# First-sweep down-projection operand sums: one column sum moved from the vector engine to an accumulating Pool-queue DMA

A Trainium2 kernel in raw Bass, reviewed for correctness before it was run.

## The reference

~~~python
import math
import jax, jax.numpy as jnp
from jax import lax
import numpy as np
D_MODEL = 1024
BATCH = 1
SEQ = 512
DEPTH = 1
HGRN_HEADS = 4
HGRN_DK = 128
HGRN_DV = 128
HGRN_WIDTH = HGRN_HEADS * HGRN_DV
HGRN_CHUNK = 64
ATT_HEADS = 8
ATT_DH = 64
ATT_WIDTH = ATT_HEADS * ATT_DH
IDX_HEADS = 8
IDX_DIM = 64
TOPK_MAX = 256
Q_BLOCK = 128
N_BUCKETS = 32
MAX_DISTANCE = 128
MIX_WIDTH = HGRN_WIDTH + ATT_WIDTH
FFN_HIDDEN = -(-8 * D_MODEL // (3 * 256)) * 256
EPS = 1e-6
PROJ_SIZES = (HGRN_HEADS * HGRN_DK,
              HGRN_HEADS * HGRN_DK,
              HGRN_WIDTH,
              HGRN_WIDTH,
              ATT_WIDTH,
              ATT_WIDTH,
              ATT_WIDTH,
              IDX_HEADS * IDX_DIM,
              IDX_DIM,
              IDX_HEADS)
PROJ_TOTAL = sum(PROJ_SIZES)
PROJ_SPLITS = tuple(int(v) for v in np.cumsum(PROJ_SIZES)[:-1])
kernel_name = "hymba_hgrn2_dsa_sandwich_block"
def rmsnorm(x, gain):
    xf = x.astype(jnp.float32)
    xf = xf * lax.rsqrt(jnp.mean(xf * xf, axis=-1, keepdims=True) + EPS)
    return (xf * gain.astype(jnp.float32)).astype(x.dtype)
def hgrn2_mixer(q, f_logit, i, g, lb, gnorm):
    B, S, _ = q.shape
    C = HGRN_CHUNK
    nc = S // C
    f32 = jnp.float32
    qf = jax.nn.silu(q.astype(f32))
    f = lb + (1.0 - lb) * jax.nn.sigmoid(f_logit.astype(f32))
    log_f = jnp.log(f)
    kf = 1.0 - f
    vf = i.astype(f32)
    def to_chunks(t, d):
        return t.reshape(B, nc, C, HGRN_HEADS, d).transpose(1, 0, 3, 2, 4)
    xs = (to_chunks(qf, HGRN_DK), to_chunks(kf, HGRN_DK),
          to_chunks(vf, HGRN_DV), to_chunks(log_f, HGRN_DK))
    causal = jnp.tril(jnp.ones((C, C), dtype=bool))[None, None, :, :, None]
    def step(state, chunk):
        qb, kb, vb, gb = chunk
        b = jnp.cumsum(gb, axis=2)
        diff = b[:, :, :, None, :] - b[:, :, None, :, :]
        decay = jnp.exp(jnp.where(causal, diff, -jnp.inf))
        scores = jnp.einsum('bhtk,bhtsk,bhsk->bhts', qb, decay, kb)
        o = (jnp.einsum('bhts,bhsv->bhtv', scores, vb)
             + jnp.einsum('bhtk,bhkv->bhtv', qb * jnp.exp(b), state))
        b_last = b[:, :, -1:, :]
        new_state = (jnp.exp(b_last[:, :, 0, :])[..., None] * state
                     + jnp.einsum('bhsk,bhsv->bhkv', kb * jnp.exp(b_last - b), vb))
        return new_state, o
    s0 = jnp.zeros((B, HGRN_HEADS, HGRN_DK, HGRN_DV), f32)
    _, o = lax.scan(step, s0, xs)
    o = o.transpose(1, 0, 3, 2, 4).reshape(B, S, HGRN_HEADS, HGRN_DV)
    o = rmsnorm(o, gnorm).reshape(B, S, HGRN_WIDTH)
    return (o * jax.nn.silu(g.astype(f32))).astype(q.dtype)
def t5_bucket(n):
    n = jnp.maximum(n, 0)
    max_exact = N_BUCKETS // 2
    nf = jnp.maximum(n, 1).astype(jnp.float32)
    large = max_exact + (jnp.log(nf / max_exact) / math.log(MAX_DISTANCE / max_exact)
                         * (N_BUCKETS - max_exact)).astype(jnp.int32)
    large = jnp.minimum(large, N_BUCKETS - 1)
    return jnp.where(n < max_exact, n, large)
def dsa_mixer(q, k, v, q_idx, k_idx, w_idx, rel_bias):
    B, S = q.shape[0], q.shape[1]
    top = min(TOPK_MAX, S // 4)
    nb = S // Q_BLOCK
    f32 = jnp.float32
    scale = ATT_DH ** -0.5
    k_idx32 = k_idx.astype(f32) * (IDX_DIM ** -0.5)
    w32 = w_idx.astype(f32) * (IDX_HEADS ** -0.5)
    bias_tab = rel_bias.astype(f32)
    key_pos = jnp.arange(S, dtype=jnp.int32)
    gather = jax.vmap(lambda src, idx: src[idx])
    def blocks(t):
        return t.reshape((B, nb, Q_BLOCK) + t.shape[2:]).swapaxes(0, 1)
    def one_block(xs):
        qb, qib, wb, blk = xs
        qpos = blk * Q_BLOCK + jnp.arange(Q_BLOCK, dtype=jnp.int32)
        causal = key_pos[None, :] <= qpos[:, None]
        dots = jnp.einsum('bqhd,bsd->bqhs', qib.astype(f32), k_idx32)
        score = jnp.einsum('bqh,bqhs->bqs', wb, jax.nn.relu(dots))
        score = jnp.where(causal[None], score, -jnp.inf)
        _, sel = lax.top_k(score, top)
        k_sel = gather(k, sel)
        v_sel = gather(v, sel)
        dist = qpos[None, :, None] - sel
        bias = bias_tab[t5_bucket(dist)]
        logits = (jnp.einsum('bqhd,bqkhd->bqhk', qb, k_sel).astype(f32) * scale
                  + bias.transpose(0, 1, 3, 2))
        logits = jnp.where((dist >= 0)[:, :, None, :], logits, -jnp.inf)
        p = jax.nn.softmax(logits, axis=-1)
        return jnp.einsum('bqhk,bqkhd->bqhd', p.astype(v.dtype), v_sel)
    out = lax.map(one_block, (blocks(q), blocks(q_idx), blocks(w32),
                              jnp.arange(nb, dtype=jnp.int32)))
    return out.swapaxes(0, 1).reshape(B, S, ATT_WIDTH)
def setup_inputs(seed: int = 0) -> dict:
    key = jax.random.key(seed)
    ks = jax.random.split(key, 14)
    f32 = jnp.float32
    n = lambda k, shape, s: jax.random.normal(k, shape, f32) * s
    return {
        "x": n(ks[0], (BATCH, SEQ, D_MODEL), 1.0),
        "w_in": n(ks[1], (DEPTH, D_MODEL, PROJ_TOTAL), D_MODEL ** -0.5),
        "lb_logits": n(ks[2], (DEPTH + 1, HGRN_HEADS * HGRN_DK), 0.5),
        "hgrn_gnorm": 1.0 + n(ks[3], (DEPTH, HGRN_DV), 0.1),
        "rel_bias": n(ks[4], (N_BUCKETS, ATT_HEADS), 0.5),
        "w_o": n(ks[5], (DEPTH, MIX_WIDTH, D_MODEL), MIX_WIDTH ** -0.5),
        "norm_pre_mix": 1.0 + n(ks[6], (DEPTH, D_MODEL), 0.1),
        "norm_post_mix": 1.0 + n(ks[7], (DEPTH, D_MODEL), 0.1),
        "norm_pre_ffn": 1.0 + n(ks[8], (DEPTH, D_MODEL), 0.1),
        "norm_post_ffn": 1.0 + n(ks[9], (DEPTH, D_MODEL), 0.1),
        "w_gate": n(ks[10], (DEPTH, D_MODEL, FFN_HIDDEN), D_MODEL ** -0.5),
        "w_up": n(ks[11], (DEPTH, D_MODEL, FFN_HIDDEN), D_MODEL ** -0.5),
        "w_down": n(ks[12], (DEPTH, FFN_HIDDEN, D_MODEL), FFN_HIDDEN ** -0.5),
    }
def reference(x, w_in, lb_logits, hgrn_gnorm, rel_bias, w_o, norm_pre_mix, norm_post_mix,
              norm_pre_ffn, norm_post_ffn, w_gate, w_up, w_down):
    B, S, _ = x.shape
    lb_all = jnp.cumsum(jax.nn.softmax(lb_logits.astype(jnp.float32), axis=0), axis=0)
    for l in range(DEPTH):
        h = rmsnorm(x, norm_pre_mix[l])
        proj = jnp.einsum('bsd,de->bse', h, w_in[l])
        hq, hf, hi, hg, aq, ak, av, iq, ik, iw = jnp.split(proj, PROJ_SPLITS, axis=-1)
        y_a = hgrn2_mixer(hq, hf, hi, hg, lb_all[l], hgrn_gnorm[l])
        y_b = dsa_mixer(aq.reshape(B, S, ATT_HEADS, ATT_DH),
                        ak.reshape(B, S, ATT_HEADS, ATT_DH),
                        av.reshape(B, S, ATT_HEADS, ATT_DH),
                        iq.reshape(B, S, IDX_HEADS, IDX_DIM), ik, iw, rel_bias)
        y = jnp.einsum('bse,ed->bsd', jnp.concatenate([y_a, y_b.astype(y_a.dtype)], axis=-1), w_o[l])
        x = x + rmsnorm(y, norm_post_mix[l])
        h = rmsnorm(x, norm_pre_ffn[l])
        ff = jax.nn.silu(jnp.einsum('bsd,df->bsf', h, w_gate[l])) * jnp.einsum('bsd,df->bsf', h, w_up[l])
        ff = jnp.einsum('bsf,fd->bsd', ff, w_down[l])
        x = x + rmsnorm(ff, norm_post_ffn[l])
    return x
_drawn_inputs = setup_inputs
def setup_inputs(seed=0):
    import zlib
    import numpy as np
    out = dict(_drawn_inputs(seed))
    spreads = {}
    factors = {}
    for name, (base, spread) in spreads.items():
        noise = np.random.default_rng([zlib.crc32(name.encode()), seed]).standard_normal(out[name].shape)
        drawn = base * np.exp(spread * noise) if base else spread * noise
        out[name] = __import__('jax').numpy.asarray(drawn.astype(out[name].dtype))
    for name, factor in factors.items():
        out[name] = (out[name] * factor).astype(out[name].dtype)
    return out
~~~

## The kernel before

This version passed the check below.

Parts that the change does not touch are left out, as marked.

~~~python
from contextlib import ExitStack
import numpy as np
import concourse.bass as bass
from concourse import mybir
P = 128
F32 = mybir.dt.float32
F32R = mybir.dt.float32r
U32 = mybir.dt.uint32
ALU = mybir.AluOpType
ACT = mybir.ActivationFunctionType
HEADS_A, DK = 4, 128
HEADS_B, DH = 8, 64
TOPK_MAX = 256
N_BUCKETS, MAX_DISTANCE = 32, 128
EPS = 1e-6
FUTURE = -2.0e38
TAKEN = -3.0e38
CLOSED = 1.0e30
def bucket_onehot(seq):
    exact = N_BUCKETS // 2
    n = np.maximum(seq - 1 - np.arange(seq + P), 0)
    large = exact + (np.log(np.maximum(n, 1) / exact) / np.log(MAX_DISTANCE / exact)
# ... lines 23 to 25 left out
def hymba_layer(nc, x, w_in, lb_logits, hgrn_gnorm, rel_bias, w_o, norm_pre_mix, norm_post_mix,
                norm_pre_ffn, norm_post_ffn, w_gate, w_up, w_down, onehot, out):
    _, S, D = x.shape
    F = w_gate.shape[2]
    TB = S // P
    KT = D // P
    FT = F // P
    W = HEADS_A * DK
    TOP = min(TOPK_MAX, S // 4)
    assert (S, D, W, TB, KT, FT, TOP) == (512, 1024, 512, 4, 8, 22, 128)
    CH = KT * 256
    x_d, out_d = x[0], out[0]
    wi, wo, wg, wu, wd = w_in[0], w_o[0], w_gate[0], w_up[0], w_down[0]
    NEAR = 2 * P
    grow = nc.dram_tensor("bias_row", [HEADS_B, S + P], F32, kind="Internal").ap()
    vscr = nc.dram_tensor("odd_v_rows", [TB // 2, P, W], F32, kind="Internal").ap()
    vmir = nc.dram_tensor("odd_v_rows_mirror", [TB // 2, P, W], F32, kind="Internal").ap()
    x2_d = nc.dram_tensor("x2_aside", [P, TB * D], F32, kind="Internal").ap()
    gscr = nc.dram_tensor("bias_by_distance", [HEADS_B, P, NEAR + P], F32, kind="Internal").ap()
    SEG = {"f": W, "q": 0, "i": 2 * W, "g": 3 * W, "aq": 4 * W, "ak": 5 * W, "av": 6 * W, "iq": 7 * W}
    chunks = [("iq", 0), ("iq", 1), ("ikw", 0)]
    chunks += [(s, c) for s in ("f", "q", "i", "av", "g", "aq", "ak") for c in range(2)]
    J_WO = len(chunks)
    chunks += [("wo", c) for c in range(KT // 2)]
    J_FF = len(chunks)
    for c in range(FT // 2):
        chunks += [("gate", c), ("up", c)]
    J_DN = len(chunks)
    chunks += [("down", c) for c in range(FT // 2)]
    NCH = len(chunks)
    IKW = DH + HEADS_B
# ... lines 57 to 63 left out
    LEVELS = [1, 2, 4, 8, 16, 32, 64]
    G_L0 = first_group["i"] + 1
    LEVEL_AT = {G_L0 + l: l for l in range(len(LEVELS))}
    G_DIAG = G_L0 - 1
    G_ENDS, G_KEYS, G_STATE, G_REC, G_YNORM, G_YTURN, G_YGATE = (G_L0 + len(LEVELS) + n for n in (0, 1, 2, 3, 4, 8, 9))
    AHEAD = 3
    G_TOPK = first_group["f"] + 2
    UNITS = TB * HEADS_B
    DOTS = (TB - 1) * HEADS_B
    TURN_LAG, PV_LAG = 3, 5
    unit_order = [(0, h) for h in range(HEADS_B - 2)] + [(1, h) for h in range(5)] + [(0, HEADS_B - 2), (0, HEADS_B - 1)]
    unit_order += [(1, h) for h in range(5, HEADS_B)] + [(b, h) for b in range(2, TB) for h in range(HEADS_B)]
    LAST_KEYS = unit_order.index((0, HEADS_B - 2))
    BESIDE = {len(groups) - 2: (4, range(4)), len(groups) - 1: (3, range(4, 9))}
    COPY_FIRST = (LAST_KEYS - 2, LAST_KEYS)
    SB = [j for j in range(J_FF + 4, J_DN)]
    NS = len(SB)
    S_HI = CH + 3 * 512
    S_BANKS = ((4, 5, 6), (1, 2, 3))
    Y_A_AT = {23 + 2 * h: h for h in range(HEADS_A)}
    TURN_BANK = (4, 6, 4, 2)
    NB = 9
    STEPS = [("one", c) for c in range(NB)] + [("all", NB)] + [("two", c) for c in range(NB)]
    STEPS += [("all", c) for c in range(NB + 1, FT // 2)]
    ND = len(STEPS)
    MID = NB
    with ExitStack() as ctx:
        def sb(name, shape, dt=F32):
            return ctx.enter_context(nc.sbuf_tensor(name, shape, dt))
        def sem(name):
            return ctx.enter_context(nc.semaphore(name))
        PS = ctx.enter_context(nc.psum_tensor("PS", [P, 8, 512], F32))
        with ExitStack() as low:
            hT_f = low.enter_context(nc.sbuf_tensor("hT_f", [P, 2 * KT * S], F32))
        hT_hi = sb("hT_hi", [P, KT, S], F32R)
        hT_lo = sb("hT_lo", [P, KT, S], F32R)
        with ExitStack() as low:
            W_f = low.enter_context(nc.sbuf_tensor("W_f", [P, 6, CH], F32))
        with ExitStack() as low:
            W_r = low.enter_context(nc.sbuf_tensor("W_r", [P, 6, CH], F32R))
# ... lines 104 to 108 left out
        A1 = low.enter_context(nc.sbuf_tensor("A1", [P, N1], F32))
        low.close()
        with ExitStack() as low:
            low.enter_context(nc.sbuf_tensor("A1_front", [P, 6144], F32))
            QK = low.enter_context(nc.sbuf_tensor("QK", [P, 3, HEADS_B, S], F32R))
        with ExitStack() as low:
            low.enter_context(nc.sbuf_tensor("A1_most", [P, 18432], F32))
            w_x = low.enter_context(nc.sbuf_tensor("w_x", [P, 2, CH], F32R))
# ... lines 117 to 119 left out
        with ExitStack() as low:
            A2_r = low.enter_context(nc.sbuf_tensor("A2_r", [P, N2], F32R))
        A2 = sb("A2", [P, N2])
        with ExitStack() as low:
            ah0 = low.enter_context(nc.sbuf_tensor("ah0", [P, 1024], F32R))
# ... lines 125 to 145 left out
        QS, QX, KS = QK[:, 0], QK[:, 1], QK[:, 2]
        gT, ya, av = a1(0, 2048), a1(2048, 2048), a1(4096, 2048)
        ROW = 96
        gain_row, gain_in_last, pick_last, iwT = A1[ROW:ROW + 1, 4096:5120], A1[0:ROW + 1, 4096:5120], A1[0:ROW + 1, 6144:6144 + P], a1(5120, 512)
        V = a1(6144, 2048)
        Z = [a1(8192, 2048), a1(10240, 2048)]
        A = a1(19456, 2048)
# ... lines 153 to 158 left out
        DOT_BANK = (4, 5, 7)
        BM = [a1(18432, 512), a1(18944, 512), a1(3072, 512)]
        QK_BANK = (7, 1, 0)
        Pb = [a1(19456 + 512 * i, 512) for i in range(4)]
        PT = [a1(21504 + 512 * i, 512) for i in range(2)]
# ... lines 164 to 168 left out
        DECAY = {1: bT}
# ... lines 170 to 180 left out
        SC = {1: A2[:, 6144:6400], 2: A2[:, 6400:6784], 3: A2[:, 6784:7296]}
# ... lines 182 to 184 left out
        T_HI = {1: s_t[:, 0, :], 2: s_t[:, 1, :], 3: w_lo[:, 1, 0:1024], 4: A2_r[:, 5888:6912]}
        T_LO = {1: s_t[:, 2, :], 2: s_t[:, 3, :], 3: w_lo[:, 1, 1024:2048], 4: A2_r[:, 6912:7936]}
        T_RAW = {1: a1(20480, 1024), 2: a1(21504, 1024), 3: a1(2048, 1024), 4: A2[:, 6912:7936]}
        RING = (0, 1, 4)
        SUMS = (3, 2)
# ... lines 190 to 205 left out
        STACKED = [g for g in range(len(groups)) if groups[g][1] in ("iq", "ikw", "aq", "ak")]
# ... lines 207 to 267 left out
        s_key = sem("seventh_head_keys")
        s_yb = sem("attention_y_normed")
        s_ybt = sem("attention_yT_psum")
        s_yha = sem("recurrent_yT_hi_ready")
        s_yla = sem("recurrent_yT_lo_ready")
        s_yhi = sem("attention_yT_hi_ready")
        s_ylo = sem("attention_yT_lo_ready")
        s_mid = sem("x_and_gains_landed")
        s_wo = sem("mix_out_psum")
        s_x2 = sem("x2_ready")
        s_gu = sem("gate_up_psum")
        s_fs = sem("gate_sigmoid")
        s_si = sem("gate_silu")
        s_fr = sem("ff_raw_ready")
        s_fhi = sem("ff_hi_ready")
        s_flo = sem("ff_lo_ready")
        s_xs = sem("early_rows_joined")
        s_t4 = sem("row_sums_ready")
        s_thi = sem("row_sums_hi")
        s_tlo = sem("row_sums_lo")
        s_raw3 = [sem(f"block_raw_landed{i}") for i in range(3)]
        s_sum = sem("block_sums_ready")
        s_wh = [sem("first_columns_hi"), sem("block_sums_hi"), sem("last_columns_hi")]
        s_wl = [sem("first_columns_lo"), sem("block_sums_lo"), sem("last_columns_lo")]
        s_prod = sem("block_products")
        s_seed = sem("block_products_passed_on")
        s_gu2 = sem("block_results")
        s_p7 = sem("seventh_product_psum")
        s_p7s = sem("seventh_product_sbuf")
        s_cut = sem("last_columns_joined")
        s_free = sem("block_results_taken")
        s_x2s = sem("x2_set_aside")
        s_x2r = sem("x2_back")
        s_row = sem("ff_row_sums_ready")
        s_dw = [sem(f"down_raw_landed{i}") for i in range(4)]
        s_dsum = sem("down_sums_ready")
        s_dhi = sem("down_hi_ready")
        s_dlo = sem("down_lo_ready")
        s_step = sem("down_step_done")
        s_acc = sem("first_sweep_products")
        s_u = sem("first_sweep_copied")
        s_join = sem("first_sweep_joined")
        s_go = sem("gain_out_landed")
        s_dn = sem("down_psum")
        s_fin = sem("final_ready")
        s_out = sem("out_stored")
        def hb(t, h):
            return t[:, h * S:(h + 1) * S]
        def block_done(i):
            if not 0 <= i - PV_LAG < UNITS:
                return None
            b, h = unit_order[i - PV_LAG]
            return b if h == HEADS_B - 1 and b < TB - 1 else None
        def qk_bank(i):
            return 6 if i % 3 == 2 and i <= LAST_KEYS else QK_BANK[i % 3]
        def ended(b):
            return unit_order.index((b, HEADS_B - 1)) + 1
        def indexer_beside(g):
            n = (g - first_group["f"]) * KT - 6
            return range(min(max(n, 0), DOTS), min(max(n + KT, 0), DOTS))
        def level_bank(l, p):
            return 4 + 2 * (l % 2) + p
        def last_of_chunk(g):
            return g + 1 == len(groups) or groups[g + 1][0] != groups[g][0]
        def evacuated(eng, g):
            eng.wait_ge(s_ev[g % 4], g // 4 + 1)
        NORMS = [("in", t) for t in range(TB)] + [("hgrn", 0)]
        for t in range(TB):
            NORMS += [("mix", t), ("ffn", t)]
        NORMS += [("out", t) for t in range(TB)]
        def norm(kind, t):
            return NORMS.index((kind, t)) + 1
        def turned_to_sbuf(eng, u, copy):
# ... lines 341 to 352 left out
        def raw_src(j):
# ... lines 354 to 356 left out
            if kind in ("wo", "down"):
                src = wo if kind == "wo" else wd
                return src[c * 2 * P:(c + 1) * 2 * P, :].rearrange("(k p) n -> p k n", p=P)
            if kind in ("i", "av"):
# ... lines 361 to 364 left out
        J_IKW = 2
# ... lines 366 to 376 left out
        W_SLOT = {J_FF - 1: 2, J_FF: 0, J_FF + 1: 1, J_FF + 2: 3, J_FF + 3: 0}
# ... lines 378 to 395 left out
        WL = (0, 3, 2, 4)
        def step_raw(d):
            return W_f[:, WL[d % 4], :]
        def step_lo(d):
# ... lines 400 to 417 left out
        def pieces(t):
            return t.rearrange("p (k n) -> p k n", n=256)
        def down_landed(eng, d):
            eng.wait_ge(s_dw[d % 4], sum(32 if STEPS[e][0] == "one" else 16 for e in range(d % 4, d + 1, 4)))
        def steps_done(eng, n):
            if n == NB:
                eng.wait_ge(s_acc, 4)
            else:
                eng.wait_ge(s_step, n - (n > NB))
        def sums_before(d):
            return sum(STEPS[e][0] != "all" for e in range(d + 1))
        def block_raw(n):
            return ring3(n).rearrange("p (k c) -> p k c", k=KT)
# ... lines 431 to 469 left out
        def _(sp):
# ... lines 471 to 487 left out
            for n, j in enumerate(range(J_FF + 4, J_DN)):
# ... lines 489 to 492 left out
                else:
                    sp.wait_ge(s_gu2, 2 * (n - 2))
                sp.dma_start(view(ring3(n), j), raw_src(j)).then_inc(s_raw3[n % 3], 16)
            for d, (kind, c) in enumerate(STEPS):
                if d == 0:
                    sp.wait_ge(s_gu2, 2 * (NS - 2))
                elif d < 3:
                    sp.wait_ge(s_prod, 3 * (NS - 2 + d))
                elif d == 3:
                    sp.wait_ge(s_gu2, 2 * NS)
                else:
                    steps_done(sp, d - 3)
                x, y = [wd[(2 * c + k) * P:(2 * c + k + 1) * P, :] for k in range(2)]
                if kind == "one":
                    sp.dma_start(step_raw(d)[:, 0:D], x).then_inc(s_dw[d % 4], 16)
                    sp.dma_start(step_raw(d)[:, D:D + 512], y[:, 512:D]).then_inc(s_dw[d % 4], 16)
                elif kind == "two":
                    sp.dma_start(step_raw(d)[:, 0:D], y).then_inc(s_dw[d % 4], 16)
                else:
                    sp.dma_start(view(step_raw(d), J_DN + c), raw_src(J_DN + c)).then_inc(s_dw[d % 4], 16)
            for t in range(TB):
                for half in range(2):
# ... lines 515 to 519 left out
        def _(pool):
            n_chain = [0]
            def link(ins):
                n_chain[0] += 1
                ins.then_inc(s_pool, 1)
# ... lines 525 to 527 left out
            def inv_root(col, n, width):
                link(pool.tensor_scalar(ms[:, col:col + n], ss[:, col:col + n], 1.0 / width, EPS, ALU.mult, ALU.add))
                pool.tensor_tensor(rstd[:, col:col + n], ms[:, col:col + n], mhalf[:, 0:n], ALU.pow).then_inc(s_rs, 1)
            link(pool.memset(ident[:, :], 0.0))
            pool.affine_select(out=ident[:, :], in_=ident[:, :], compare_op=ALU.not_equal, fill=1.0, base=0,
                               pattern=[[-1, P]], channel_multiplier=1).then_inc(s_const, 1)
            link(pool.memset(mhalf[:, :], -0.5))
            for t in range(2):
                pool.wait_ge(s_ss, norm("in", t))
# ... lines 537 to 540 left out
            for t in range(2, TB):
                pool.wait_ge(s_ss, norm("in", t))
                inv_of(t)
            link(pool.memset(lmask[:, :, :, :], 1.0))
            for l, z in enumerate(LEVELS):
                for e, (first, step) in enumerate(((0, 1), (P - 1, -1))):
                    v = lmask[:, l, e, :].rearrange("p (n z) -> p n z", z=z)
                    link(pool.affine_select(out=v, in_=v, compare_op=ALU.is_ge, fill=0.0, base=first,
                                            pattern=[[-2 * z, 64 // z], [0, z]], channel_multiplier=step))
                    link(pool.affine_select(out=v, in_=v, compare_op=ALU.is_ge, fill=0.0, base=z - 1 - first,
                                            pattern=[[2 * z, 64 // z], [0, z]], channel_multiplier=-step))
            link(pool.memset(mirror[:, :], 0.0))
            link(pool.affine_select(out=mirror[:, :], in_=mirror[:, :], compare_op=ALU.not_equal, fill=1.0, base=1 - P,
                                    pattern=[[1, P]], channel_multiplier=1))
            link(pool.memset(M0[:, :], 0.0))
            pool.affine_select(out=M0[:, :], in_=M0[:, :], compare_op=ALU.is_ge, fill=CLOSED, base=0,
                               pattern=[[-1, P]], channel_multiplier=1).then_inc(s_const, 1)
# ... lines 558 to 581 left out
            pool.wait_ge(s_far, 16)
            pool.tensor_copy(Bh[:, :, 0:S - NEAR], far[:, :].unsqueeze(2).to_broadcast([P, HEADS_B, S - NEAR])
                             ).then_inc(s_bfar, 1)
            pool.wait_ge(s_adv, 2)
            for a, gain in enumerate((norm_post_mix, norm_pre_ffn)):
                pool.dma_start(gain_mid[:, a, :], gain[0, :].partition_broadcast(P)).then_inc(s_mid, 16)
            pool.wait_ge(s_ss, norm("hgrn", 0))
            inv_root(16, 16, DK)
            pool.wait_ge(s_rs, norm("hgrn", 0))
            for h in range(HEADS_B):
                evacuated(pool, first_group["aq"] + h // 2)
                pool.tensor_copy(QX[0:DH, h, :], QS[DH:P, h, :].bitcast(F32)).then_inc(s_qx, 1)
                pool.wait_ge(s_qx, h + 1)
            pool.wait_ge(s_bh, 16 * HEADS_B)
            pool.wait_ge(s_bfar, 1)
            for u in range(UNITS):
                b, h = unit_order[u]
                n = (b + 1) * P
                if h == 0 and b:
                    pool.wait_ge(s_mask, b)
                if u == 2:
                    pool.wait_ge(s_yt, TB)
                if u >= 3:
                    pool.wait_ge(s_nm, u - 2)
                M = M0[:, :] if b == 0 else SC[b]
                pool.tensor_tensor(BM[u % 3][:, 0:n], M, Bh[:, h, (TB - 1 - b) * P:S], ALU.subtract).then_inc(s_bm, 1)
            pool.wait_ge(s_bm, UNITS)
            for t in range(TB):
                pool.dma_start(x2[:, t, :], x_d[t * P:(t + 1) * P, :]).then_inc(s_mid, 16)
            for k in range(TB):
                pool.wait_ge(s_ss, norm("mix", k))
                inv_of(4 + k)
                pool.wait_ge(s_ss, norm("ffn", k))
                inv_of(8 + k)
            pool.wait_ge(s_x2, TB)
            pool.dma_start(x2_d, A2[:, 0:TB * D]).then_inc(s_x2s, 16)
            pool.wait_ge(s_gu2, 2 * NS)
            pool.dma_start(gain_out, norm_post_ffn[0, :].partition_broadcast(P)).then_inc(s_go, 16)
            pool.wait_ge(s_x2s, 16)
            steps_done(pool, NB)
            pool.dma_start(A2[:, 0:TB * D], x2_d).then_inc(s_x2r, 16)
            for t in range(TB):
                pool.wait_ge(s_ss, norm("out", t))
                inv_of(12 + t)
        @block.scalar
        def _(act):
            def split(j):
                raw_landed(act, j)
                slot_free(act, j)
                act.activation(w_split(j)[0], raw_view(j), ACT.Copy).then_inc(s_hi, 1)
            def turn_hi(n, banks, t):
                act.wait_ge(s_hps, n + 1)
                act.activation(hT_hi[:, :, t * P:(t + 1) * P],
                               PS[:, banks:banks + 2, :].rearrange("p a (k t) -> p (a k) t", t=P),
                               ACT.Copy).then_inc(s_hhi, 1)
            act.dma_start(gain_row, norm_pre_mix).then_inc(s_gin, 16)
            def square_in(t):
                act.wait_ge(s_x[t], 16)
                if t:
                    act.wait_ge(s_sq, t)
                act.activation(ya[:, 0:D], xin[:, t, :], ACT.Square, accum_out=ss[:, t:t + 1]).then_inc(s_sq, 1)
                act.wait_ge(s_sq, t + 1)
                act.activation(ms[:, t:t + 1], ss[:, t:t + 1], ACT.Copy, scale=1.0 / D, bias=EPS).then_inc(s_ss, 1)
            def split_first_rest():
                raw_landed(act, 0)
                act.activation(w_split(0)[0][:, 4:8, :], raw_view(0)[:, 4:8, :], ACT.Copy).then_inc(s_hi, 1)
            square_in(0)
            square_in(1)
            turn_hi(0, TURN_BANK[0], 0)
            turn_hi(1, TURN_BANK[1], 1)
            square_in(2)
            square_in(3)
            split_first_rest()
# ... lines 655 to 840 left out
            def columns_of_step_hi(d):
                kind, c = STEPS[d]
                if kind == "all":
                    down_landed(act, d)
                else:
                    act.wait_ge(s_dsum, sums_before(d))
                if kind == "one":
                    if c == 4:
                        act.wait_ge(s_gu2, 2 * NS)
                    act.activation(kept(c), pieces(step_raw(d)[:, 1536:2048]), ACT.Copy)
                if d < 2:
                    act.wait_ge(s_gu2, 2 * (NS - 1))
                elif d == 2:
                    act.wait_ge(s_prod, 3 * NS)
                else:
                    steps_done(act, d - 2)
                n = 1536 if kind == "two" else CH
                act.activation(step_hi(d)[:, 0:n], step_raw(d)[:, 0:n], ACT.Copy).then_inc(s_dhi, 1)
            def rows_of_step_hi(d):
                kind, c = STEPS[d]
                if d == 1:
                    act.wait_ge(s_p7, NS)
                elif d == 2:
                    act.wait_ge(s_prod, 3 * NS)
                elif d >= 3:
                    steps_done(act, d - 2)
# ... lines 867 to 889 left out
            last_hi(0)
            for n in range(NS):
                if n:
                    pass_on(n - 1, 2)
                if n + 1 < NS:
                    first_hi(n + 1)
                else:
# ... lines 897 to 901 left out
                pass_on(n, 0)
                if n + 1 < NS:
                    sums_to_hi(n + 1)
                else:
                    columns_of_step_hi(0)
                if n % 2:
                    act.wait_ge(s_cut, n)
                    act.wait_ge(s_gu2, 2 * n)
                    if n > 1:
                        act.wait_ge(s_fr, n + 3)
# ... lines 912 to 914 left out
                if n + 1 < NS:
                    if n:
                        act.wait_ge(s_gu2, 2 * n)
                    last_hi(n + 1)
                act.wait_ge(s_p7, n + 1)
# ... lines 920 to 954 left out
        def _(dve):
            n_chain = [0]
            def link(ins):
                n_chain[0] += 1
                ins.then_inc(s_dve, 1)
# ... lines 960 to 1042 left out
            def later_states():
                dve.wait_ge(s_T, len(LEVELS))
                dve.wait_ge(s_st0, 1)
                for c in range(1, TB - 1):
                    dve.wait_ge(s_kv, c + 1)
                    for h in range(HEADS_A):
                        own = slice(h * P, (h + 1) * P)
                        o = dve.scalar_tensor_tensor(out=St[:, c, own], in0=St[:, c - 1, own], scalar=eB[:, h, c:c + 1],
                                                     in1=PS[:, 4 + c, own], op0=ALU.mult, op1=ALU.add)
                    o.then_inc(s_st, 1)
                    dve.wait_ge(s_st, c)
# ... lines 1054 to 1126 left out
            def y_norm_b(b):
                u = slice(8 * b, 8 * b + 8)
                dve.wait_ge(s_ex, ended(b))
                link(dve.reciprocal(rs[:, u], sm[:, u]))
                dve.wait_ge(s_pv, ended(b))
                if b >= 2:
# ... lines 1133 to 1136 left out
            def attend(i):
                if i < UNITS:
# ... lines 1139 to 1143 left out
                    dve.tensor_tensor_reduce(Pb[i % 4][:, 0:n], PS[:, qk_bank(i), 0:n], BM[i % 3][:, 0:n], 1.0,
                                             3.4e38, ALU.add, ALU.min, nm[:, i:i + 1]).then_inc(s_nm, 1)
                if (i - TURN_LAG) % 2 == 1 and TURN_LAG <= i < UNITS + TURN_LAG:
                    turned_to_sbuf(dve, i - TURN_LAG, dve.tensor_copy)
# ... lines 1148 to 1155 left out
            for g, (j, kind, _, m) in enumerate(groups):
# ... lines 1157 to 1166 left out
                for u in indexer_beside(g):
# ... lines 1168 to 1177 left out
                    else:
                        dve.wait_ge(s_sc, u)
                        o = dve.scalar_tensor_tensor(out=SC[b], in0=rl[u % 3][:, 0:n], scalar=iw[:, b, h:h + 1],
                                                     in1=SC[b], op0=ALU.mult, op1=ALU.add)
                    o.then_inc(s_sc, 1)
                if j + 2 == AHEAD and last_of_chunk(g):
# ... lines 1184 to 1201 left out
                if g == first_group["q"] - 1:
                    for h in range(HEADS_A):
                        evacuated(dve, first_group["f"] + h)
                        o = dve.tensor_scalar(hb(bT, h), hb(kT, h), lbw[:, 5, h:h + 1], lbw[:, 4, h:h + 1],
                                              ALU.mult, ALU.add)
                    link(o)
                    for e in range(2):
                        o = dve.tensor_scalar(chunks_of(kT, e), in_row_order(bT, e), -1.0, 1.0, ALU.mult, ALU.add)
                    o.then_inc(s_f, 1)
                if g == G_STATE:
# ... lines 1212 to 1229 left out
            def add_mix(k):
                dve.wait_ge(s_ss, norm("mix", k))
                link(dve.tensor_tensor(scr[k], PS[:, 2 * k:2 * k + 2, :].rearrange("p a n -> p (a n)"),
                                       gain_mid[:, 0, :], ALU.mult))
                dve.wait_ge(s_rs, norm("mix", k))
                dve.scalar_tensor_tensor(out=x2[:, k, :], in0=scr[k], scalar=rstd[:, 4 + k:5 + k],
                                         in1=x2[:, k, :], op0=ALU.mult, op1=ALU.add).then_inc(s_x2, 1)
            def norm_x2(k):
                dve.wait_ge(s_rs, norm("ffn", k))
# ... lines 1239 to 1254 left out
            dve.tensor_tensor(xsum, hT_hi[:, :, 0:S // 2].bitcast(F32), hT_lo[:, :, 0:S // 2].bitcast(F32),
                              ALU.add).then_inc(s_xs, 1)
            turn_lo(TB + 3, 6, 3)
            def silu(f, bank):
# ... lines 1259 to 1270 left out
            def row_sums():
                r1, r2, r4 = [tiles_of(T_RAW[i]) for i in (1, 2, 4)]
                dve.wait_ge(s_xs, 1)
                link(dve.tensor_tensor(r1, late_rows(0), early(0), ALU.subtract))
                dve.tensor_tensor(r2, late_rows(1), r1, ALU.subtract).then_inc(s_t4, 1)
                dve.wait_ge(s_t4, 1)
# ... lines 1277 to 1281 left out
            def block_sums(n):
# ... lines 1283 to 1289 left out
                own = sums_raw(n)
                link(dve.tensor_tensor(own[:, 0:2], corner, w[:, 0:4, P:2 * P].unsqueeze(1).to_broadcast([P, 2, 4, P]),
                                       ALU.add))
                dve.tensor_tensor(own[:, 2], own[:, 1], w[:, 0:4, 0:P], ALU.add).then_inc(s_sum, 1)
                dve.wait_ge(s_sum, 2 * n + 1)
                dve.tensor_tensor(w[:, 0:4, P:2 * P], own[:, 2], w[:, 4:8, 0:P], ALU.add).then_inc(s_sum, 1)
            def columns_lo(n, i):
                dve.wait_ge(s_wh[2 if i else 0], n + 1)
# ... lines 1298 to 1302 left out
            def sums_lo(n):
                dve.wait_ge(s_wh[1], n + 1)
                dve.tensor_tensor(sums_lo_of(n), sums_raw(n), sums_hi(n).bitcast(F32), ALU.subtract).then_inc(s_wl[1], 1)
            def cut(n):
                dve.wait_ge(s_gu2, 2 * n + 1)
                dve.wait_ge(s_p7s, n + 1)
                if n and n % 2 == 0:
                    dve.wait_ge(s_fr, n + 4)
                dve.tensor_tensor(halves(mixed), results_of(n)[1], shared.unsqueeze(1).to_broadcast([P, 2, 256]),
                                  ALU.subtract).then_inc(s_cut, 1)
                dve.wait_ge(s_cut, n + 1)
            def take(n):
                first = results_of(n)[0]
                if n % 2 == 0:
                    dve.wait_ge(s_fs, n + 5)
                    link(dve.tensor_tensor(halves(sig[0]), first, halves(sig[0]), ALU.mult))
                    dve.wait_ge(s_fs, n + 6)
                    dve.tensor_tensor(sig[1], mixed, sig[1], ALU.mult).then_inc(s_free, 1)
                    dve.wait_ge(s_free, n // 2 + 1)
                else:
                    dve.wait_ge(s_gu2, 2 * n + 2)
                    dve.tensor_tensor(halves(fraw[n + 3]), first, halves(sig[0]), ALU.mult).then_inc(s_fr, 1)
                    dve.tensor_tensor(fraw[n + 4], mixed, sig[1], ALU.mult).then_inc(s_fr, 1)
            def ff_row_sums(c):
                if c == 0:
                    dve.wait_ge(s_x2s, 16)
                dve.wait_ge(s_fr, FT if c == NB - 1 else 2 * c + 2)
                p = pair_raw(c)
                own = pieces(row_sums_of(A2, c))
                link(dve.tensor_tensor(own, p[:, 0:2][:, ::-1], p[:, 1:4:2][:, ::-1], ALU.subtract))
                dve.tensor_tensor(p[:, 1], own[:, 0], p[:, 0], ALU.subtract).then_inc(s_row, 1)
            def step_sums(d):
                kind, c = STEPS[d]
                down_landed(dve, d)
                q = step_raw(d).rearrange("p (q n) -> p q n", q=4)
                if kind == "one":
                    link(dve.tensor_tensor(q[:, 2], q[:, 2], q[:, 1], ALU.add))
                    dve.tensor_tensor(q[:, 1], q[:, 0], q[:, 1], ALU.add)
                    dve.tensor_tensor(q[:, 3], q[:, 2], q[:, 0], ALU.add).then_inc(s_dsum, 1)
                else:
                    p = pair_raw(c)
                    dve.tensor_tensor(pieces(q[:, 2]), kept(c), pieces(q[:, 0]), ALU.add)
                    dve.tensor_tensor(p[:, 1], p[:, 1], p[:, 2], ALU.add).then_inc(s_dsum, 1)
            def columns_of_step_lo(d):
                n = 1536 if STEPS[d][0] == "two" else CH
                dve.wait_ge(s_dhi, d + 1)
                dve.tensor_tensor(step_lo(d)[:, 0:n], step_raw(d)[:, 0:n], step_hi(d)[:, 0:n].bitcast(F32),
                                  ALU.subtract).then_inc(s_dlo, 1)
            def rows_of_step_lo(d):
                kind, c = STEPS[d]
                hi = rows_hi(d).bitcast(F32)
                dve.wait_ge(s_fhi, d + 1)
                if kind == "one":
                    dve.tensor_tensor(row_sums_of(A2_r, c), row_sums_of(A2, c), hi[:, 0:512], ALU.subtract)
                    dve.tensor_tensor(rows_lo(d), a1(2 * c * S, S), hi[:, 512:1024], ALU.subtract).then_inc(s_flo, 1)
                elif kind == "two":
                    dve.tensor_tensor(pair_lo(c)[:, 256:1024], a1(2 * c * S + 256, 768), hi[:, 0:768],
                                      ALU.subtract).then_inc(s_flo, 1)
                else:
                    dve.tensor_tensor(pair_lo(c), a1(2 * c * S, 2 * S), hi, ALU.subtract).then_inc(s_flo, 1)
            def join_first_sweep():
                one, three = [[x[:, 512 * t:512 * (t + 1)] for t in range(2)] for x in (first_sum, third_sum)]
                dve.wait_ge(s_acc, 2)
                for t in range(2):
                    dve.wait_ge(s_u, t + 1)
                    dve.tensor_tensor(one[t], PS[:, 1 + 2 * t, :], one[t], ALU.add).then_inc(s_join, 1)
                dve.wait_ge(s_acc, 3)
                for t in range(2):
                    dve.wait_ge(s_join, t + 1)
                    dve.tensor_tensor(PS[:, 4 + 2 * t, :], PS[:, 4 + 2 * t, :], one[t], ALU.add).then_inc(s_join, 1)
                dve.wait_ge(s_acc, 4)
                for t in range(2):
                    dve.tensor_tensor(PS[:, 1 + 2 * t, :], PS[:, 5 + 2 * t, :], one[t], ALU.subtract).then_inc(s_join, 1)
                for t in range(2):
# ... lines 1377 to 1397 left out
            ff_mul(3, S_BANKS[1][2])
            for n in range(NS):
                if n + 1 < NS:
                    block_sums(n + 1)
                if n:
                    cut(n - 1)
                if n + 1 < NS:
                    columns_lo(n + 1, 0)
                    sums_lo(n + 1)
# ... lines 1407 to 1409 left out
                if n:
                    take(n - 1)
                if n + 1 < NS:
                    columns_lo(n + 1, 1)
                if n % 2 == 0 and n // 2 < NB - 1:
                    ff_row_sums(n // 2)
                if n + 2 == NS:
                    step_sums(0)
                    rows_of_step_lo(0)
            columns_of_step_lo(1)
            rows_of_step_lo(1)
            cut(NS - 1)
            take(NS - 1)
            step_sums(2)
            for d in range(2, MID):
# ... lines 1425 to 1428 left out
                if d == 4:
                    ff_row_sums(NB - 1)
            rows_of_step_lo(MID)
            columns_of_step_lo(MID)
            step_sums(MID + 1)
            join_first_sweep()
            for d in range(MID + 1, ND):
                if d + 1 < ND and STEPS[d + 1][0] == "two":
                    step_sums(d + 1)
                columns_of_step_lo(d)
# ... lines 1439 to 1441 left out
            for t in range(TB):
                o = fin[:, t % 2, D:2 * D]
                if t < TB - 1:
                    dve.wait_ge(s_ss, norm("out", t))
                    link(dve.tensor_tensor(o, PS[:, 2 * t:2 * t + 2, :].rearrange("p a n -> p (a n)"), gain_out,
                                           ALU.mult))
                else:
                    for half in range(2):
                        c = slice(half * 512, (half + 1) * 512)
                        dve.wait_ge(s_sqh, 2 * half + 1)
                        link(dve.tensor_tensor(o[:, c], PS[:, 2 * t + half, :], gain_out[:, c], ALU.mult))
                dve.wait_ge(s_rs, norm("out", t))
                for half in range(2):
                    c = slice(half * 512, (half + 1) * 512)
                    dve.scalar_tensor_tensor(out=x2[:, t, c], in0=o[:, c], scalar=rstd[:, 12 + t:13 + t],
                                             in1=x2[:, t, c], op0=ALU.mult, op1=ALU.add).then_inc(s_fin, 1)
        @block.tensor
        def _(pe):
# ... lines 1460 to 1746 left out
            GATE_UP_BANKS = {J_FF: (0, 1), J_FF + 1: (2, 3), J_FF + 2: S_BANKS[0][1:], J_FF + 3: S_BANKS[1][1:]}
# ... lines 1748 to 1777 left out
            for n in range(NS):
# ... lines 1779 to 1784 left out
                if n:
                    pe.wait_ge(s_wl[2], n)
                    pe.wait_ge(s_seed, 3 * n)
                    block_product(n - 1, 4).then_inc(s_gu2, 1)
                    block_product(n - 1, 3).then_inc(s_gu2, 1)
                pe.wait_ge(s_wl[1], n + 1)
                pe.wait_ge(s_seed, 3 * n + 1)
# ... lines 1792 to 1826 left out
            step_ready(0)
            pe.wait_ge(s_free, NS // 2)
            step_product(0, 7, True)
            pe.wait_ge(s_wl[2], NS)
            pe.wait_ge(s_seed, 3 * NS)
            block_product(NS - 1, 4).then_inc(s_gu2, 1)
            block_product(NS - 1, 3).then_inc(s_gu2, 1)
            step_product(0, 5, True)
            step_product(0, 1, True, (0,))
# ... lines 1836 to 1844 left out
            for i in (1, 6, 7, 5):
                step_product(NB - 1, i).then_inc(s_acc, 1)
            step_ready(MID)
            for half, wait, n in ((0, s_u, 0), (1, s_join, 4)):
# ... lines 1849 to 1870 left out
_INS = ['x', 'w_in', 'lb_logits', 'hgrn_gnorm', 'rel_bias', 'w_o', 'norm_pre_mix', 'norm_post_mix',
        'norm_pre_ffn', 'norm_post_ffn', 'w_gate', 'w_up', 'w_down']
_OUTS = [((1, 512, 1024), 'float32')]
def kernel(**inputs):
# ... lines 1875 to 1880 left out
    for name in _INS:
        a = _np.ascontiguousarray(inputs[name])
        arrays[f"in_{name}_dram"] = a
        args.append(nc.dram_tensor(f"in_{name}_dram", a.shape, _mybir.dt.from_np(a.dtype), kind="ExternalInput").ap())
    onehot = bucket_onehot(inputs["x"].shape[1])
    arrays["onehot_dram"] = onehot
    args.append(nc.dram_tensor("onehot_dram", onehot.shape, _mybir.dt.from_np(onehot.dtype),
                               kind="ExternalInput").ap())
    for i, (shape, dtype) in enumerate(_OUTS):
        dt = _mybir.dt.from_np(_np.dtype(dtype))
        args.append(nc.dram_tensor(f"out_{i}_dram", shape, dt, kind="ExternalOutput").ap())
# ... lines 1892 to 1896 left out
~~~

## The change

Each "one" step of the down projection needs three column sums of the raw weight rows, and the vector engine built all of them. The change has the Pool queue add the second half of the first weight row block, straight from DRAM, onto the columns that already hold the second half of the other block. This takes one 512-column add per step off the vector engine. A new semaphore, `s_dadd`, tells that engine when the sum has landed, before it forms the last sum from it.

~~~diff
--- before.py
+++ after.py
@@ -300,8 +300,9 @@
         s_x2r = sem("x2_back")
         s_row = sem("ff_row_sums_ready")
         s_dw = [sem(f"down_raw_landed{i}") for i in range(4)]
         s_dsum = sem("down_sums_ready")
+        s_dadd = sem("down_first_sum_landed")
         s_dhi = sem("down_hi_ready")
         s_dlo = sem("down_lo_ready")
         s_step = sem("down_step_done")
         s_acc = sem("first_sweep_products")
@@ -614,9 +615,13 @@
                 pool.wait_ge(s_ss, norm("ffn", k))
                 inv_of(8 + k)
             pool.wait_ge(s_x2, TB)
             pool.dma_start(x2_d, A2[:, 0:TB * D]).then_inc(s_x2s, 16)
-            pool.wait_ge(s_gu2, 2 * NS)
+            for d in range(NB):
+                c = STEPS[d][1]
+                down_landed(pool, d)
+                pool.dma_start(step_raw(d)[:, D:D + 512], wd[2 * c * P:(2 * c + 1) * P, 512:D],
+                               accum_op=ALU.add).then_inc(s_dadd, 16)
             pool.dma_start(gain_out, norm_post_ffn[0, :].partition_broadcast(P)).then_inc(s_go, 16)
             pool.wait_ge(s_x2s, 16)
             steps_done(pool, NB)
             pool.dma_start(A2[:, 0:TB * D], x2_d).then_inc(s_x2r, 16)
@@ -1335,10 +1340,10 @@
                 kind, c = STEPS[d]
                 down_landed(dve, d)
                 q = step_raw(d).rearrange("p (q n) -> p q n", q=4)
                 if kind == "one":
-                    link(dve.tensor_tensor(q[:, 2], q[:, 2], q[:, 1], ALU.add))
-                    dve.tensor_tensor(q[:, 1], q[:, 0], q[:, 1], ALU.add)
+                    link(dve.tensor_tensor(q[:, 1], q[:, 0], q[:, 1], ALU.add))
+                    dve.wait_ge(s_dadd, 16 * (d + 1))
                     dve.tensor_tensor(q[:, 3], q[:, 2], q[:, 0], ALU.add).then_inc(s_dsum, 1)
                 else:
                     p = pair_raw(c)
                     dve.tensor_tensor(pieces(q[:, 2]), kept(c), pieces(q[:, 0]), ALU.add)
~~~

## The check

The check is the build for the chip, then a run in the instruction-level simulator with its race detector on. The run must end, and the outputs must be finite and agree with the reference within bounds. The ways it can end:

A. it passes
B. a data race: two accesses to the same memory (SBUF, PSUM or DRAM) that nothing orders, a PSUM bank conflict among them
C. a semaphore race: a wait that different increments can meet, or an increment or clear that is not ordered with a wait and can change what the wait sees
D. deadlock or hang: instructions wait on each other for ever, whether the build finds the cycle, the simulator stops, or the run times out
E. NaN or inf turns up in an output or on the way
F. wrong values: finite, but they differ from the reference by more than the check allows
G. a read of memory that was never written or still holds another tile's data, or an access out of bounds
H. the build refuses the kernel: no space, an operand or instruction that the hardware rules do not allow, or a check of the builder such as low-precision accumulation
I. the chip stops the program with an error

## The review, before the run

**Arithmetic.** `CH` is 2048, so `q` has four 512-column parts: q0 = x[0:512], q1 = x[512:1024], q2 = y[512:1024], q3 unfilled. The DMA adds `wd[2 * c * P:(2 * c + 1) * P, 512:D]`, which is x[512:1024], into `D:D + 512`, which is q2. That matches the old first add. `q[:, 1] = q0 + q1` no longer has to follow it, because the DMA reads x from DRAM and not q1. q3 = q2 + q0 is unchanged. All is fp32.

**Legality.** The accumulate is issued from Pool, source and destination are both F32, and rows are contiguous over 128 partitions. The Trainium skill's DMA page reserves accumulate for the software path, and this is that path.

**Accumulate against the loads.** `down_landed(pool, d)` waits for 32 per "one" step on `s_dw[d % 4]`, so both loads have landed before the read-modify-write. The next load into that slot is step d+4, after `steps_done(sp, d + 1)`. That follows the PE, ACT, `s_dsum` and the vector wait on `s_dadd`. Slot reuse, and Pool as a new waiter on `s_dw`, are therefore sound provided the `s_dadd` wait is sound.

**`link` count.** There is still one per "one" step. q3 does not read q1, and `s_dsum` still rises once.

**`gain_out`.** The removed `s_gu2` wait is covered. Pool waits for load 3, which SP issues only after `s_gu2` reaches `2 * NS`. The later gain load still signals `s_go`.

**Deadlock.** Load 8 needs steps 0 to 4, which need only accumulates 0 to 5, already issued. Accumulate 0 needs only load 0. The x2 reload still waits for `s_x2s` and `s_acc`. No cycle found.

**`s_dadd`, the least trusted place.** All nine DMAs increment one semaphore by 16, and Pool never waits on it between issues. The vector engine waits for intermediate totals: `dve.wait_ge(s_dadd, 16 * (d + 1))`, so 16, 32, up to 144.

For this to identify DMA d, DMA d+1 must not be able to increment before DMA d has finished. Between accumulates 0 and 1, Pool waits only for `s_dw[1]` to reach 32. SP issues load 1 when `s_prod` reaches `3 * (NS - 1)`, meaning the products of block NS-2. Those do not depend on `step_sums(0)`, which the vector engine runs in its iteration n = NS-2, after the operands for block NS-1. So load 1 can land, and accumulate 1 be issued, while accumulate 0 is in flight and the wait for 16 is open.

In steady state load d needs only steps up to d-4. Accumulates d-2 and d-1 need not be complete when accumulate d is issued.

Sharing the Pool queue gives no completion order. The DMA page says up to 16 engines finish independently, and that two in-flight DMAs on one semaphore can fill a count before the earlier has landed. For example, 10 increments from accumulate 0 and 6 from accumulate 1 make 16 while part of q2 still lacks its addend.

The surrounding code avoids this pattern: `s_raw3` has three semaphores and `s_dw` has four, one per slot. The new semaphore has no such rotation. A detector that checks which increments can meet a wait should object here. Rotating `s_dadd` over the four slots, or waiting for each accumulate before issuing the next, would close it.

If the detector instead reported the q2 bytes, the same hole would appear as a data race. If it treated Pool DMAs as completing in order, the kernel would pass.

Chances: A 12%, B 8%, C 72%, D 2%, E 0.5%, F 1.5%, G 0.5%, H 3%, I 0.5%.

Forecast: C.

## The result

The version failed with a semaphore race.

~~~text
SemaphoreRace: Pool (I-471) increments semaphore 226:down_first_sum_landed from 16 to 32 and is not ordered after DVE (I-2845)'s wait for it >= 16, which can be met by Pool (I-469) (incremented it to 16) and also by this update: on hardware the wait may pass after either.
~~~

## The repair

A later version passed the same check. Against the failing version:

~~~diff
--- before.py
+++ after.py
@@ -295,19 +295,19 @@
         s_p7 = sem("seventh_product_psum")
         s_p7s = sem("seventh_product_sbuf")
         s_cut = sem("last_columns_joined")
         s_free = sem("block_results_taken")
         s_x2s = sem("x2_set_aside")
         s_x2r = sem("x2_back")
         s_row = sem("ff_row_sums_ready")
         s_dw = [sem(f"down_raw_landed{i}") for i in range(4)]
         s_dsum = sem("down_sums_ready")
-        s_dadd = sem("down_first_sum_landed")
+        s_dadd = [sem(f"down_first_sum_landed{i}") for i in range(4)]
         s_dhi = sem("down_hi_ready")
         s_dlo = sem("down_lo_ready")
         s_step = sem("down_step_done")
         s_acc = sem("first_sweep_products")
         s_u = sem("first_sweep_copied")
         s_join = sem("first_sweep_joined")
         s_go = sem("gain_out_landed")
         s_dn = sem("down_psum")
         s_fin = sem("final_ready")
@@ -614,19 +614,19 @@
                 inv_of(4 + k)
                 pool.wait_ge(s_ss, norm("ffn", k))
                 inv_of(8 + k)
             pool.wait_ge(s_x2, TB)
             pool.dma_start(x2_d, A2[:, 0:TB * D]).then_inc(s_x2s, 16)
             for d in range(NB):
                 c = STEPS[d][1]
                 down_landed(pool, d)
                 pool.dma_start(step_raw(d)[:, D:D + 512], wd[2 * c * P:(2 * c + 1) * P, 512:D],
-                               accum_op=ALU.add).then_inc(s_dadd, 16)
+                               accum_op=ALU.add).then_inc(s_dadd[d % 4], 16)
             pool.dma_start(gain_out, norm_post_ffn[0, :].partition_broadcast(P)).then_inc(s_go, 16)
             pool.wait_ge(s_x2s, 16)
             steps_done(pool, NB)
             pool.dma_start(A2[:, 0:TB * D], x2_d).then_inc(s_x2r, 16)
             for t in range(TB):
                 pool.wait_ge(s_ss, norm("out", t))
                 inv_of(12 + t)
         @block.scalar
         def _(act):
@@ -1336,19 +1336,19 @@
                 own = pieces(row_sums_of(A2, c))
                 link(dve.tensor_tensor(own, p[:, 0:2][:, ::-1], p[:, 1:4:2][:, ::-1], ALU.subtract))
                 dve.tensor_tensor(p[:, 1], own[:, 0], p[:, 0], ALU.subtract).then_inc(s_row, 1)
             def step_sums(d):
                 kind, c = STEPS[d]
                 down_landed(dve, d)
                 q = step_raw(d).rearrange("p (q n) -> p q n", q=4)
                 if kind == "one":
                     link(dve.tensor_tensor(q[:, 1], q[:, 0], q[:, 1], ALU.add))
-                    dve.wait_ge(s_dadd, 16 * (d + 1))
+                    dve.wait_ge(s_dadd[d % 4], 16 * (d // 4 + 1))
                     dve.tensor_tensor(q[:, 3], q[:, 2], q[:, 0], ALU.add).then_inc(s_dsum, 1)
                 else:
                     p = pair_raw(c)
                     dve.tensor_tensor(pieces(q[:, 2]), kept(c), pieces(q[:, 0]), ALU.add)
                     dve.tensor_tensor(p[:, 1], p[:, 1], p[:, 2], ALU.add).then_inc(s_dsum, 1)
             def columns_of_step_lo(d):
                 n = 1536 if STEPS[d][0] == "two" else CH
                 dve.wait_ge(s_dhi, d + 1)
                 dve.tensor_tensor(step_lo(d)[:, 0:n], step_raw(d)[:, 0:n], step_hi(d)[:, 0:n].bitcast(F32),
~~~

## Why

**The fault.** Nine accumulating DMAs share one counter. Pool runs `for d in range(NB):` with `NB = 9`, and each trip ends in `.then_inc(s_dadd, 16)`. Between two issues Pool waits only in `down_landed(pool, d)`, which concerns the raw loads on `s_dw[d % 4]`. It never waits for the previous accumulate, nor for the vector engine to have passed its own wait. The vector engine meanwhile waits for running totals: `dve.wait_ge(s_dadd, 16 * (d + 1))`.

**Counting the message out.** The semaphore starts at 0 and each trip adds 16. The increment to 16 (I-469) is accumulate 0, and the one from 16 to 32 (I-471) is accumulate 1. The wait for at least 16 (I-2845) is the one in `step_sums(0)`.

Nothing holds accumulate 1 behind that wait. It needs load 1, which SP issues after `sp.wait_ge(s_prod, 3 * (NS - 2 + d))`. `J_DN - J_FF` is 22, so `NS` is 18 and that target is 51. By the counts, this is the products of 17 blocks, through block 16.

The vector engine reaches `step_sums(0)` in trip 16 of its block loop (`if n + 2 == NS:`), after preparing operands for block 17. The products of block 16 do not depend on it. Load 1 can therefore land, and accumulate 1 can be issued, while accumulate 0 is in flight and the wait for 16 is still open.

Sixteen counts can then come from either DMA or from a mixture. The tool says so: "on hardware the wait may pass after either". Being on the same Pool queue does not order the two completions; the Trainium skill's DMA page says that DMAs finish engine by engine and that two in flight on one semaphore can fill each other's count.

**The repair.** It has three changed places, and all belong to the cure:
- `s_dadd` becomes four semaphores.
- The increment goes to `s_dadd[d % 4]`.
- The wait becomes `dve.wait_ge(s_dadd[d % 4], 16 * (d // 4 + 1))`.

Slot 0 carries accumulates 0, 4 and 8, up to 48. Slots 1 to 3 carry two each, up to 32.

Accumulate 1 now touches a different semaphore from the wait of step 0. The next increment of slot 0 is accumulate 4. It needs load 4, which SP issues after `steps_done(sp, d - 3)`, that is, after step 0 is done. That step needs its high part on the scalar engine, which waits in `act.wait_ge(s_dsum, sums_before(d))`. In a "one" step the vector engine raises `s_dsum` only after passing the `s_dadd` wait. The same chain holds for every d and d + 4.

So each counter has one accumulate in flight per wait. This is a real cure and not a silencing, and the repaired version passed the same check.

The repair leaves alone the accumulating DMA itself, its DRAM slice, the reordered vector adds and the removed `s_gu2` wait on Pool. They passed unchanged once the counters were split.

**Not settled.** The tool reported only the first pair. The later pairs, such as accumulates 1 and 2, have the same shape but are not in the message. Whether the columns at `D:D + 512` would also have been reported as a data race is not shown. The lines that raise `s_step` and `s_prod` are left out, so those two links are read from the counts and names and from the passing run.

## On a chip

Yes, it could do harm: the wait for 16 could pass on a mixture of both DMAs' increments, and the vector engine could form `q[:, 3]` from columns that in some partitions still lack their addend. This rests on the Trainium skill's DMA page, which reports stale partitions, seen in one test program on trn2, for two DMAs in flight on one semaphore. No run on a chip is shown, and how often these two accumulates would overlap in practice is not known.

## The review in hindsight

The review named the fault and chose the right letter. The deciding step was to ask what separates one accumulate from the next on Pool: "Pool never waits on it between issues". It then worked the pair 0 and 1 out with the `s_prod` target of load 1 and the place of `step_sums(0)` in the vector engine's loop, and found no order between them. That is exactly the pair in the message.

It also saw that `s_raw3` and `s_dw` rotate over slots while the new semaphore does not, and it proposed the rotation that the repair uses. Its remark that slot reuse is sound once the `s_dadd` wait is sound also supplied the chain that orders accumulate d + 4 after wait d.

It also said that "waiting for each accumulate before issuing the next, would close it". That alternative was not run; only the rotation is shown to pass.

## What to carry to other kernels

When a series of DMAs is given a completion semaphore, ask for every intermediate wait whether the next DMA on that semaphore can be issued before the wait has passed. A shared queue does not order completions, so while several are in flight a running total such as `16 * (d + 1)` does not say which DMA has landed. Use one semaphore per in-flight slot, matched to the rotation of the buffers, and check that the slot's next increment depends on the step that consumed the earlier one.
